# A change to a kernel

A Trainium2 kernel in Tile. Each change is traced through the code before it is run; then its result is given, and at the end why.

## The inputs

From the reference program:

~~~python
D_MODEL = 1024
BATCH = 1
SEQ = 256
DEPTH = 2
N_A_LAYERS = DEPTH // 2
N_B_LAYERS = DEPTH - N_A_LAYERS
HEAD_DIM = 64
SB_HEADS = D_MODEL // HEAD_DIM
SWA_Q_HEADS = D_MODEL // HEAD_DIM
SWA_KV_HEADS = 4
SWA_GROUP = SWA_Q_HEADS // SWA_KV_HEADS
WINDOW = 128
Q_BLOCK = 128
D_FF = 2816
ROPE_THETA = 10000.0
RMS_EPS = 1e-6
FFN_RES_SCALE = 0.5
kernel_name = "yoco_stickbreak_swa_sink_macaron"
_drawn_inputs = setup_inputs
def setup_inputs(seed: int = 0) -> dict:
    key = jax.random.key(seed)
    ks = jax.random.split(key, 20)
    f32 = jnp.float32
    def w(k, shape, fan_in):
        return jax.random.normal(k, shape, f32) * (fan_in ** -0.5)
    def gain(k, shape):
        return 1.0 + 0.02 * jax.random.normal(k, shape, f32)
    return {
        "x": jax.random.normal(ks[0], (BATCH, SEQ, D_MODEL), f32),
        "ffn1_norm": gain(ks[1], (DEPTH, D_MODEL)),
        "ffn1_w_in": w(ks[2], (DEPTH, D_MODEL, 2 * D_FF), D_MODEL),
        "ffn1_w_out": w(ks[3], (DEPTH, D_FF, D_MODEL), D_FF),
        "mix_norm": gain(ks[4], (DEPTH, D_MODEL)),
        "ffn2_norm": gain(ks[5], (DEPTH, D_MODEL)),
        "ffn2_w_in": w(ks[6], (DEPTH, D_MODEL, 2 * D_FF), D_MODEL),
        "ffn2_w_out": w(ks[7], (DEPTH, D_FF, D_MODEL), D_FF),
        "sb_w_qkv": w(ks[8], (N_A_LAYERS, D_MODEL, 3 * SB_HEADS * HEAD_DIM), D_MODEL),
        "sb_w_o": w(ks[9], (N_A_LAYERS, SB_HEADS * HEAD_DIM, D_MODEL), SB_HEADS * HEAD_DIM),
        "kv_norm": gain(ks[10], (D_MODEL,)),
        "kv_w": w(ks[11], (D_MODEL, 2 * SWA_KV_HEADS * HEAD_DIM), D_MODEL),
        "swa_w_q": w(ks[12], (N_B_LAYERS, D_MODEL, SWA_Q_HEADS * HEAD_DIM), D_MODEL),
        "swa_sinks": 0.5 * jax.random.normal(ks[13], (N_B_LAYERS, SWA_Q_HEADS), f32),
        "swa_w_o": w(ks[14], (N_B_LAYERS, SWA_Q_HEADS * HEAD_DIM, D_MODEL), SWA_Q_HEADS * HEAD_DIM),
        "final_norm": gain(ks[15], (D_MODEL,)),
    }
def setup_inputs(seed=0):
    import zlib
    import numpy as np
    out = dict(_drawn_inputs(seed))
    spreads = {}
    factors = {'ffn1_norm': 4.679,
     'mix_norm': 4.036,
     'ffn2_norm': 5.643,
     'kv_norm': 8.0,
     'swa_sinks': 31.089,
     'final_norm': 8.177}
    for name, (base, spread) in spreads.items():
        noise = np.random.default_rng([zlib.crc32(name.encode()), seed]).standard_normal(out[name].shape)
        drawn = base * np.exp(spread * noise) if base else spread * noise
        out[name] = __import__('jax').numpy.asarray(drawn.astype(out[name].dtype))
    for name, factor in factors.items():
        out[name] = (out[name] * factor).astype(out[name].dtype)
    return out
~~~

## The kernel

This version passes the check below. Lines that stand in the diff are not repeated here, as marked.

~~~python
from contextlib import ExitStack
import concourse.bass as bass
import concourse.tile as tile
from concourse import bass_utils, mybir
from concourse.masks import make_identity
from concourse._compat import with_exitstack
F32 = mybir.dt.float32
F32R = mybir.dt.float32r
BF16 = mybir.dt.bfloat16
AF = mybir.ActivationFunctionType
ALU = mybir.AluOpType
AX = mybir.AxisListType
P = 128
D = 1024
KD = D // P
NT = 2
S = NT * P
DFF = 2816
KF = DFF // P
HD = 64
H = 16
# ... lines 22 to 28 stand in the diff
    tc: tile.TileContext,
    x, ffn1_norm, ffn1_w_in, ffn1_w_out, mix_norm, ffn2_norm, ffn2_w_in, ffn2_w_out,
    sb_w_qkv, sb_w_o, kv_norm, kv_w, swa_w_q, swa_sinks, swa_w_o, final_norm,
    rope, out,
):
    nc = tc.nc
    PE, ACT, DVE, POOL = nc.tensor, nc.scalar, nc.vector, nc.gpsimd
    def sb(name, bufs, **kw):
        return ctx.enter_context(tc.tile_pool(name=name, bufs=bufs, **kw))
    const = sb("const", 1)
    hpool = sb("hpool", 1)
    npool = sb("npool", 2)
    xtp = sb("xtp", 1)
    rawp = sb("rawp", 3)
    pairp = sb("pairp", 5)
    kvp = sb("kvp", 1)
    psum = sb("psum", 3, space=bass.MemoryType.PSUM)
    def big(name):
# ... lines 47 to 52 stand in the diff
        hi = pairp.tile([P, a, b], F32R, name="w_hi", tag="hi")
        lo = pairp.tile([P, a, b], F32R, name="w_lo", tag="lo")
        st = a // pieces
        for i in range(0, a, st):
            sl = slice(i, i + st)
# ... lines 58 to 72 stand in the diff
    POOL.tensor_copy(out=identb, in_=ident)
    mhalf = const.tile([P, 1], F32, name="mhalf")
    POOL.memset(mhalf, -0.5)
    def triangle(name, base, sign, value, dt):
        f = const.tile([P, P], F32, name=name + "_f", tag="tri_f", bufs=2)
        POOL.memset(f, 0.0)
        POOL.affine_select(out=f, in_=f, compare_op=ALU.is_ge, fill=value, base=base,
                           pattern=[[-sign, P]], channel_multiplier=sign)
        m = const.tile([P, P], dt, name=name)
        POOL.tensor_copy(out=m, in_=f)
        return m
    mask_sb = triangle("mask_sb", -1, -1, NEG, BF16)
    mask_own = triangle("mask_own", 0, 1, NEG, BF16)
    mask_prev = triangle("mask_prev", -1, -1, NEG, BF16)
    ntri = triangle("ntri", -1, -1, -1.0, F32R)
    onesf = const.tile([P, P], F32, name="onesf", tag="tri_f", bufs=2)
# ... lines 89 to 98 stand in the diff
            sl = slice(j * 512, (j + 1) * 512)
            junk = npool.tile([P, 512], BF16, name="junk", tag="junk", bufs=1)
            ACT.activation(out=junk, in_=h[t][:, sl], func=AF.Square, scale=1.0 / 32.0,
                           accum_out=ssq[:, j:j + 1])
        base = npool.tile([P, 1], F32, name="base", tag="base", bufs=4)
        DVE.scalar_tensor_tensor(out=base, in0=ssq[:, 0:1], scalar=EPS, in1=ssq[:, 1:2],
                                 op0=ALU.add, op1=ALU.add)
        rstd = npool.tile([P, 1], F32, name="rstd", tag="rstd", bufs=4)
        POOL.tensor_tensor(out=rstd, in0=base, in1=mhalf, op=ALU.pow)
        return rstd
    def scaled(t, rstd, g):
        xn = npool.tile([P, D], F32, name="xn", tag="xn")
        for j in range(2):
            sl = slice(j * 512, (j + 1) * 512)
            DVE.scalar_tensor_tensor(out=xn[:, sl], in0=h[t][:, sl], scalar=rstd, in1=g[:, sl],
                                     op0=ALU.mult, op1=ALU.mult)
        return xn
# ... lines 116 to 147 stand in the diff
            ts_ = slice(t * P, (t + 1) * P)
# ... lines 149 to 289 stand in the diff
        DVE.tensor_mul(out=tmp[:, :, 0:32], in0=src[:, :, 32:64], in1=sin[:, :, 0:32])
        DVE.tensor_mul(out=tmp[:, :, 32:64], in0=src[:, :, 0:32], in1=sin[:, :, 32:64])
        DVE.tensor_mul(out=dst, in0=src, in1=cos)
# ... lines 293 to 432 stand in the diff
def _rope():
    import numpy as np
    half = HD // 2
    inv = (10000.0 ** (-np.arange(half, dtype=np.float64) / half)).astype(np.float32)
    ang = (np.arange(S, dtype=np.float32)[:, None] * inv[None, :]).astype(np.float64)
    cos = np.concatenate([np.cos(ang)] * 2, axis=1)
    sin = np.concatenate([-np.sin(ang), np.sin(ang)], axis=1)
    return np.ascontiguousarray(np.stack([cos, sin, cos / 8, sin / 8], axis=1).astype(np.float32))
def kernel(**inputs):
    import numpy as _np
    import concourse.bacc as _bacc
    import concourse.tile as _tile
    from concourse import mybir as _mybir
    from concourse.bass_utils import run_bass_kernel_spmd as _run
    nc = _bacc.Bacc("TRN2", target_bir_lowering=False, num_devices=1)
    arrays, args = {}, []
    given = [(name, inputs[name]) for name in _INS] + [("rope", _rope())]
    for name, a in given:
        a = _np.ascontiguousarray(a)
        arrays[f"in_{name}_dram"] = a
        args.append(nc.dram_tensor(f"in_{name}_dram", a.shape, _mybir.dt.from_np(a.dtype), kind="ExternalInput").ap())
    for i, (shape, dtype) in enumerate(_OUTS):
        dt = _mybir.dt.from_np(_np.dtype(dtype))
        args.append(nc.dram_tensor(f"out_{i}_dram", shape, dt, kind="ExternalOutput").ap())
    with _tile.TileContext(nc) as tc:
        kernel_body(tc, *args)
    r = _run(nc, [arrays], core_ids=[0])
    return r.results[0]["out_0_dram"]
~~~

## The check

Each version is built for the chip and then run in the instruction-level simulator with its race detector on. The run must end, and the outputs must be finite and agree with the reference within bounds. A version can fail by a data race, a semaphore race, a deadlock, NaN or inf, wrong values, a read of memory that it has not written, or a refusal by the build. The simulator fills memory that was never written with NaN and refuses most reads of bytes that still belong to an earlier tile. Tile gives a tile its slot at its first write; tiles of one tag take their slots in the order in which the code first writes them, while other ready work may be reordered; a deadlock over slots is found when the kernel is built.

## Change 1, to the kernel above

~~~diff
--- before.py
+++ after.py
@@ -22,7 +22,9 @@
 KVH = 4
 EPS = 1e-6
 NEG = -1.0e30
-TAIL = 6
+AHEAD = 3000
+ORDER_FFN = [(t, [k]) for k in range(KF - 6) for t in range(NT)] + [(t, list(range(KF - 6, KF))) for t in range(NT)]
+ORDER_O = [(0, [0, 1, 2, 3, 4, 5]), (1, [0, 1]), (0, [6, 7]), (1, [2, 3, 4, 5, 6, 7])]
 @with_exitstack
 def kernel_body(
     ctx: ExitStack,
@@ -47,6 +49,41 @@
         return psum.tile([P, 2, 512], F32, name=name, tag="big", bufs=3)
     def tp(name):
         return psum.tile([P, 512], F32, name=name, tag="tp", bufs=2)
+    class Weave:
+        def __init__(self):
+            self.time, self.chains, self.inside = 0.0, [], False
+        def spend(self, ns):
+            self.time += ns
+            if not self.inside:
+                for c in list(self.chains):
+                    while c in self.chains and c[0] <= self.time:
+                        self.step(c)
+        def step(self, c):
+            was, self.inside = self.inside, True
+            try:
+                with tc.high_priority(offset=AHEAD):
+                    c[0] = self.time + next(c[1])
+            except StopIteration:
+                self.chains.remove(c)
+            self.inside = was
+        def start(self, gen):
+            c = [self.time, gen]
+            self.chains.append(c)
+            self.step(c)
+            return c
+        def wait(self, *cs):
+            while any(c in self.chains for c in cs):
+                c = min(self.chains, key=lambda c: c[0])
+                self.time = max(self.time, c[0])
+                self.step(c)
+        def until(self, *cs):
+            while any(c in self.chains for c in cs):
+                yield 200
+    weave = Weave()
+    def mm(ps, lhsT, rhs, start, stop, passes=1):
+        PE.matmul(ps, lhsT=lhsT, rhs=rhs, start=start, stop=stop, skip_group_check=True)
+    def cols(n, passes=1):
+        weave.spend(passes * max(n, 256) / 2.4)
     def weights(src, a, b, pieces=2):
         raw = rawp.tile([P, a, b], F32, name="raw", tag="raw")
         nc.sync.dma_start(out=raw, in_=src)
@@ -58,15 +95,14 @@
             ACT.copy(out=hi[:, sl], in_=raw[:, sl])
             DVE.tensor_sub(out=lo[:, sl], in0=raw[:, sl], in1=hi[:, sl].bitcast(F32))
         return hi, lo
-    h = []
-    for t in range(NT):
-        ht = hpool.tile([P, D], F32, name=f"h{t}")
-        nc.scalar.dma_start(out=ht, in_=x[0, t * P:(t + 1) * P, :])
-        h.append(ht)
     def gain(vec):
         g = npool.tile([P, D], F32, name="gain", tag="gain")
         nc.scalar.dma_start(out=g, in_=vec.unsqueeze(0).to_broadcast([P, D]))
         return g
+    h = [hpool.tile([P, D], F32, name=f"h{t}") for t in range(NT)]
+    nc.sync.dma_start(out=h[0], in_=x[0, 0:P, :])
+    g_first = npool.tile([P, D], F32, name="gain", tag="gain")
+    nc.sync.dma_start(out=g_first, in_=ffn1_norm[0].unsqueeze(0).to_broadcast([P, D]))
     ident = const.tile([P, P], F32, name="ident")
     make_identity(nc, ident)
     identb = const.tile([P, P], BF16, name="identb")
@@ -89,10 +125,6 @@
     POOL.memset(onesf, -1.0)
     nones = const.tile([P, P], F32R, name="nones")
     POOL.tensor_copy(out=nones, in_=onesf)
-    sinks = const.tile([P, H], F32, name="sinks")
-    nc.scalar.dma_start(out=sinks, in_=swa_sinks[0].unsqueeze(0).to_broadcast([P, H]))
-    rp = const.tile([P, NT, 4, HD], F32, name="rp")
-    nc.scalar.dma_start(out=rp, in_=rope.rearrange("(t p) c d -> p t c d", p=P))
     def rstd_of(t):
         ssq = npool.tile([P, 2], F32, name="ssq", tag="ssq", bufs=4)
         for j in range(2):
@@ -116,32 +148,53 @@
     def split_to(hi, lo, src):
         ACT.copy(out=hi, in_=src)
         DVE.tensor_sub(out=lo, in0=src, in1=hi.bitcast(F32))
+    def transposes(ps, srcs):
+        for i, src in enumerate(srcs):
+            PE.transpose(out=ps[:, i * P:(i + 1) * P], in_=src, identity=ident)
+            cols(P)
+    def quarters(ps):
+        return ps.rearrange("p (a b) -> p a b", a=4)
     def transposed(t, xn, xh, xl):
         ts_ = slice(t * P, (t + 1) * P)
         for j in range(2):
             ps = tp("xT_ps")
-            for i in range(4):
-                k = 4 * j + i
-                PE.transpose(out=ps[:, i * P:(i + 1) * P], in_=xn[:, k * P:(k + 1) * P], identity=ident)
-            split_to(xh[:, 4 * j:4 * j + 4, ts_], xl[:, 4 * j:4 * j + 4, ts_],
-                     ps.rearrange("p (a b) -> p a b", a=4))
+            transposes(ps, [xn[:, k * P:(k + 1) * P] for k in range(4 * j, 4 * j + 4)])
+            split_to(xh[:, 4 * j:4 * j + 4, ts_], xl[:, 4 * j:4 * j + 4, ts_], quarters(ps))
     def mm3(ps, lh, ll, rh, rl, first, last):
-        PE.matmul(ps, lhsT=lh, rhs=rh, start=first, stop=False, skip_group_check=True)
-        PE.matmul(ps, lhsT=lh, rhs=rl, start=False, stop=False, skip_group_check=True)
-        PE.matmul(ps, lhsT=ll, rhs=rh, start=False, stop=last, skip_group_check=True)
+        mm(ps, lh, rh, first, False)
+        mm(ps, lh, rl, False, False)
+        mm(ps, ll, rh, False, last)
+        cols(ps.shape[-1], 3)
     def new_xT(pool, name):
-        return (pool.tile([P, KD, S], F32R, name=name + "_h"),
-                pool.tile([P, KD, S], F32R, name=name + "_l"))
-    def out_proj(ah, al, nk, w, scale, after):
+        return (pool.tile([P, KD, S], F32R, name=name + "_h", bufs=1),
+                pool.tile([P, KD, S], F32R, name=name + "_l", bufs=1))
+    def by_k(w):
+        return w.rearrange("(k p) n -> p k n", p=P)
+    def weights512(wv, c):
+        return [weights(wv[:, 4 * i:4 * i + 4, c:c + 512], 4, 512) for i in range(2)]
+    def dense512(ps, t, xT_, w):
+        xh, xl = xT_
+        ts_ = slice(t * P, (t + 1) * P)
+        for k in range(KD):
+            wh, wl = w[k // 4]
+            mm3(ps, xh[:, k, ts_], xl[:, k, ts_], wh[:, k % 4], wl[:, k % 4], k == 0, k == KD - 1)
+    def dense_T(ps, pairs, fs, xT_):
+        xh, xl = xT_
+        for j, (wh, wl) in enumerate(pairs):
+            for k in range(KD):
+                mm3(ps[:, j * S:(j + 1) * S], wh[:, k, fs], wl[:, k, fs], xh[:, k], xl[:, k],
+                    j == 0 and k == 0, k == KD - 1)
+    def out_proj(ah, al, nk, w, scale, after, order, ready=None):
         acc = [None, None]
         wt = {}
-        wv = w.rearrange("(k p) n -> p k n", p=P)
-        def load(k):
+        wv = by_k(w)
+        def mms(t, k):
             if k not in wt:
                 hi, lo = weights(wv[:, k:k + 2, :], 2, D)
                 for i in range(2):
                     wt[k + i] = (hi[:, i], lo[:, i])
-        def mms(t, k):
+            if ready:
+                weave.wait(*ready(k))
             if acc[t] is None:
                 acc[t] = big(f"acc{t}")
             wh, wl = wt[k]
@@ -149,141 +202,149 @@
             for j in range(2):
                 ns = slice(j * 512, (j + 1) * 512)
                 mm3(acc[t][:, j], ah[:, k, ts_], al[:, k, ts_], wh[:, ns], wl[:, ns], k == 0, k == nk - 1)
-        tail = nk - TAIL
-        for k in range(tail):
-            load(k)
-            for t in range(NT):
-                mms(t, k)
-        for k in range(tail, nk):
-            load(k)
-        for t in range(NT):
-            for k in range(tail, nk):
-                mms(t, k)
+        def finish(t):
             for j in range(2):
                 sl = slice(j * 512, (j + 1) * 512)
                 DVE.scalar_tensor_tensor(out=h[t][:, sl], in0=acc[t][:, j], scalar=scale, in1=h[t][:, sl],
                                          op0=ALU.mult, op1=ALU.add)
-            after(t)
-    def ffn(pool, xT, w_in, w_out, after):
-        xh, xl = xT
+            yield from after(t)
+        chains = []
+        for t, ks in order:
+            for k in ks:
+                mms(t, k)
+            if ks[-1] == nk - 1:
+                chains.append(weave.start(finish(t)))
+        return chains
+    def ffn(pool, xT_, made, w_in, w_out, after):
         hh = pool.tile([P, KF, S], F32R, name="hT_h")
         hl = pool.tile([P, KF, S], F32R, name="hT_l")
-        wv = w_in.rearrange("(k p) n -> p k n", p=P)
-        gw = [weights(wv[:, 4 * i:4 * i + 4, 0:512], 4, 512) for i in range(2)]
-        uw = [weights(wv[:, 4 * i:4 * i + 4, DFF:DFF + 512], 4, 512) for i in range(2)]
-        for t in range(NT):
+        wv = by_k(w_in)
+        gw = weights512(wv, 0)
+        uw = weights512(wv, DFF)
+        def act(t, ps):
             ts_ = slice(t * P, (t + 1) * P)
-            ps = big("gu")
-            for j, w in enumerate((gw, uw)):
-                for k in range(KD):
-                    wh, wl = w[k // 4]
-                    mm3(ps[:, j], xh[:, k, ts_], xl[:, k, ts_], wh[:, k % 4], wl[:, k % 4], k == 0, k == KD - 1)
             sg = pool.tile([P, 512], F32, name="sg0", tag="sg0", bufs=1)
             ACT.activation(out=sg, in_=ps[:, 0], func=AF.Silu)
             DVE.tensor_mul(out=sg, in0=sg, in1=ps[:, 1])
+            yield 2200
             tps = tp("hT_ps")
-            for i in range(4):
-                PE.transpose(out=tps[:, i * P:(i + 1) * P], in_=sg[:, i * P:(i + 1) * P], identity=ident)
-            split_to(hh[:, 0:4, ts_], hl[:, 0:4, ts_], tps.rearrange("p (a b) -> p a b", a=4))
-        for c in range(512, DFF, 256):
-            gh, gl = weights(wv[:, :, c:c + 256], KD, 256)
-            uh, ul = weights(wv[:, :, DFF + c:DFF + c + 256], KD, 256)
+            transposes(tps, [sg[:, i * P:(i + 1) * P] for i in range(4)])
+            split_to(hh[:, 0:4, ts_], hl[:, 0:4, ts_], quarters(tps))
+        for t in range(NT):
+            weave.wait(made[t])
+            ps = big("gu")
+            dense512(ps[:, 0], t, xT_, gw)
+            dense512(ps[:, 1], t, xT_, uw)
+            c = weave.start(act(t, ps))
+        for i in range(512, DFF, 256):
+            pairs = (weights(wv[:, :, i:i + 256], KD, 256), weights(wv[:, :, DFF + i:DFF + i + 256], KD, 256))
             for b in range(2):
-                f = c // P + b
-                fs = slice(b * P, (b + 1) * P)
+                f = i // P + b
                 ps = tp("gu_ps")
-                for j, (wh, wl) in enumerate(((gh, gl), (uh, ul))):
-                    o = ps[:, j * S:(j + 1) * S]
-                    for k in range(KD):
-                        mm3(o, wh[:, k, fs], wl[:, k, fs], xh[:, k], xl[:, k], j == 0 and k == 0, k == KD - 1)
+                dense_T(ps, pairs, slice(b * P, (b + 1) * P), xT_)
                 sg = pool.tile([P, S], F32, name="sg", tag="sg", bufs=2)
                 ACT.activation(out=sg, in_=ps[:, 0:S], func=AF.Silu)
                 DVE.tensor_mul(out=sg, in0=sg, in1=ps[:, S:2 * S])
                 split_to(hh[:, f], hl[:, f], sg)
-        out_proj(hh, hl, KF, w_out, 0.5, after)
+        weave.wait(c)
+        return out_proj(hh, hl, KF, w_out, 0.5, after, ORDER_FFN)
     xT = new_xT(xtp, "xT")
     def norm_into(g, xT_):
         def after(t):
-            transposed(t, scaled(t, rstd_of(t), g), *xT_)
+            xn = scaled(t, rstd_of(t), g)
+            yield 4500
+            transposed(t, xn, *xT_)
+            yield 1600
         return after
     def av(ops, par, w, v):
         rs = slice(par * HD, (par + 1) * HD)
         for i in range(2):
             vs = v(i)
-            PE.matmul(ops[rs, i * S:(i + 1) * S], lhsT=vs[0], rhs=w[:, i * S:(i + 1) * S],
-                      start=(i == 0), stop=False, skip_group_check=True)
-            PE.matmul(ops[rs, i * S + P:(i + 1) * S], lhsT=vs[1],
-                      rhs=w[:, 512 + i * P:512 + (i + 1) * P], start=False, stop=(i == 1),
-                      skip_group_check=True)
-    def stick_breaking(pool, oh, ol):
-        xh, xl = xT
-        wv = sb_w_qkv[0].rearrange("(k p) n -> p k n", p=P)
-        vw = [[weights(wv[:, 4 * i:4 * i + 4, 2 * D + 512 * j:2 * D + 512 * (j + 1)], 4, 512) for i in range(2)]
-              for j in range(2)]
-        v = []
-        for t in range(NT):
-            ts_ = slice(t * P, (t + 1) * P)
-            ps = big("v_ps")
-            for j in range(2):
-                for k in range(KD):
-                    wh, wl = vw[j][k // 4]
-                    mm3(ps[:, j], xh[:, k, ts_], xl[:, k, ts_], wh[:, k % 4], wl[:, k % 4], k == 0, k == KD - 1)
-            vt = pool.tile([P, D], F32, name=f"v{t}", bufs=1)
-            ACT.copy(out=vt[:, 0:512], in_=ps[:, 0])
-            DVE.tensor_copy(out=vt[:, 512:D], in_=ps[:, 1])
-            v.append(vt)
+            mm(ops[rs, i * S:(i + 1) * S], vs[0], w[:, i * S:(i + 1) * S], i == 0, False)
+            mm(ops[rs, i * S + P:(i + 1) * S], vs[1], w[:, 512 + i * P:512 + (i + 1) * P], False, i == 1)
+            cols(384, 4)
+    def two(ap):
+        return ap.rearrange("p (i q) -> p i q", i=2)
+    def twice(m):
+        return m.unsqueeze(1).to_broadcast([P, 2, P])
+    def stick_breaking(pool, oh, ol, made):
+        wv = by_k(sb_w_qkv[0])
+        v = [pool.tile([P, D], F32, name=f"v{t}", bufs=1) for t in range(NT)]
+        table = []
+        def values(j):
+            w = weights512(wv, 2 * D + 512 * j)
+            for t in range(NT):
+                weave.wait(made[t])
+                ps = tp("v_ps")
+                dense512(ps, t, xT, w)
+                ACT.copy(out=v[t][:, 512 * j:512 * (j + 1)], in_=ps)
+        ops = [None] * 4
+        def heads(g, par, qT, kT):
+            n = 2 * g + par
+            yield 700
+            if n >= 2:
+                yield from weave.until(chains[n - 2])
+            rs = slice(par * HD, (par + 1) * HD)
+            z = big("z")
+            for i in range(2):
+                mm(z[:, 0, i * S:(i + 1) * S], kT[rs, i, 0:P], qT[rs, i, :], i == 0, False)
+            for i in range(2):
+                mm(z[:, 1, i * P:(i + 1) * P], kT[rs, i, P:S], qT[rs, i, P:S], i == 0, False)
+            mm(two(z[:, 0])[:, :, 0:P], identb, twice(mask_sb), False, False)
+            mm(two(z[:, 1, 0:S]), identb, twice(mask_sb), False, True)
+            cols(768, 4)
+            cols(512)
+            zf = z.rearrange("p a b -> p (a b)")[:, 0:768]
+            e = pool.tile([P, 768], F32, name="e")
+            if not table:
+                table.append(tc.keep_in_program_order(ACT.preload_act_table_set("natural_log_exp_and_others")))
+            ACT.activation(out=e, in_=zf, func=AF.Abs)
+            with tc.issue_after(table[0].ins):
+                ACT.activation(out=e, in_=e, func=AF.Exp, scale=-1.0)
+            ACT.activation(out=e, in_=e, func=AF.Ln, bias=1.0)
+            DVE.scalar_tensor_tensor(out=e, in0=zf, scalar=0.0, in1=e, op0=ALU.max, op1=ALU.add)
+            sh = pool.tile([P, 768], F32R, name="sp_h")
+            sl = pool.tile([P, 768], F32R, name="sp_l")
+            DVE.tensor_copy(out=sh, in_=e)
+            DVE.tensor_sub(out=sl, in0=e, in1=sh.bitcast(F32))
+            yield 6000
+            for s_ in (sh, sl):
+                mm(z[:, 0], ntri, s_[:, 0:512], False, False)
+                mm(two(z[:, 0])[:, :, P:S], nones, two(s_[:, 512:768]), False, s_ is sl)
+                mm(z[:, 1, 0:S], ntri, s_[:, 512:768], False, s_ is sl)
+                cols(1024)
+            ACT.activation(out=e, in_=zf, func=AF.Exp)
+            yield 1500
+            if par == 0:
+                ops[g] = tp("o_ps")
+            else:
+                yield from weave.until(chains[n - 1])
+            av(ops[g], par, e, lambda i: [v[t][:, (4 * g + 2 * i + par) * HD:(4 * g + 2 * i + par + 1) * HD]
+                                          for t in range(NT)])
+            if par == 1:
+                split_to(oh[:, 2 * g:2 * g + 2], ol[:, 2 * g:2 * g + 2], two(ops[g]))
+                yield 1500
+        chains = []
+        values(0)
         for g in range(4):
-            qh, ql = weights(wv[:, :, 256 * g:256 * (g + 1)], KD, 256)
-            kh, kl = weights(wv[:, :, D + 256 * g:D + 256 * (g + 1)], KD, 256)
+            if g == 3:
+                values(1)
+            pairs = (weights(wv[:, :, 256 * g:256 * (g + 1)], KD, 256),
+                     weights(wv[:, :, D + 256 * g:D + 256 * (g + 1)], KD, 256))
             qT = pool.tile([P, 2, S], F32, name="qT")
             kT = pool.tile([P, 2, S], F32, name="kT")
             for b in range(2):
-                fs = slice(b * P, (b + 1) * P)
                 ps = tp("qk_ps")
-                for j, (wh, wl) in enumerate(((qh, ql), (kh, kl))):
-                    o = ps[:, j * S:(j + 1) * S]
-                    for k in range(KD):
-                        mm3(o, wh[:, k, fs], wl[:, k, fs], xh[:, k], xl[:, k], j == 0 and k == 0, k == KD - 1)
+                dense_T(ps, pairs, slice(b * P, (b + 1) * P), xT)
                 ACT.mul(out=qT[:, b], in_=ps[:, 0:S], mul=0.125)
                 DVE.tensor_copy(out=kT[:, b], in_=ps[:, S:2 * S])
-            ops = tp("o_ps")
             for par in range(2):
-                rs = slice(par * HD, (par + 1) * HD)
-                z = big("z")
-                for i in range(2):
-                    PE.matmul(z[:, 0, i * S:(i + 1) * S], lhsT=kT[rs, i, 0:P], rhs=qT[rs, i, :],
-                              start=(i == 0), stop=False, skip_group_check=True)
-                for i in range(2):
-                    PE.matmul(z[:, 1, i * P:(i + 1) * P], lhsT=kT[rs, i, P:S], rhs=qT[rs, i, P:S],
-                              start=(i == 0), stop=False, skip_group_check=True)
-                mb = mask_sb.unsqueeze(1).to_broadcast([P, 2, P])
-                z0 = z[:, 0].rearrange("p (i q) -> p i q", i=2)
-                z1 = z[:, 1, 0:S].rearrange("p (i q) -> p i q", i=2)
-                PE.matmul(z0[:, :, 0:P], lhsT=identb, rhs=mb, start=False, stop=False, skip_group_check=True)
-                PE.matmul(z1, lhsT=identb, rhs=mb, start=False, stop=True, skip_group_check=True)
-                zf = z.rearrange("p a b -> p (a b)")[:, 0:768]
-                e = pool.tile([P, 768], F32, name="e")
-                ACT.activation(out=e, in_=zf, func=AF.Abs)
-                ACT.activation(out=e, in_=e, func=AF.Exp, scale=-1.0)
-                ACT.activation(out=e, in_=e, func=AF.Ln, bias=1.0)
-                DVE.scalar_tensor_tensor(out=e, in0=zf, scalar=0.0, in1=e, op0=ALU.max, op1=ALU.add)
-                sh = pool.tile([P, 768], F32R, name="sp_h")
-                sl = pool.tile([P, 768], F32R, name="sp_l")
-                DVE.tensor_copy(out=sh, in_=e)
-                DVE.tensor_sub(out=sl, in0=e, in1=sh.bitcast(F32))
-                for s_ in (sh, sl):
-                    last = s_ is sl
-                    PE.matmul(z[:, 0], lhsT=ntri, rhs=s_[:, 0:512], start=False, stop=False, skip_group_check=True)
-                    PE.matmul(z0[:, :, P:S], lhsT=nones, rhs=s_[:, 512:768].rearrange("p (i q) -> p i q", i=2),
-                              start=False, stop=last, skip_group_check=True)
-                    PE.matmul(z[:, 1, 0:S], lhsT=ntri, rhs=s_[:, 512:768], start=False, stop=last,
-                              skip_group_check=True)
-                ACT.activation(out=e, in_=zf, func=AF.Exp)
-                def vof(i):
-                    hd = 4 * g + 2 * i + par
-                    return [v[t][:, hd * HD:(hd + 1) * HD] for t in range(NT)]
-                av(ops, par, e, vof)
-            split_to(oh[:, 2 * g:2 * g + 2], ol[:, 2 * g:2 * g + 2], ops.rearrange("p (a b) -> p a b", a=2))
+                chains.append(None)
+                chains[-1] = weave.start(heads(g, par, qT, kT))
+        return chains
+    def delayed(ns, gen):
+        yield ns
+        yield from gen
     def rotary(dst, tmp, src, t, table, nh):
         cos = rp[:, t, table].unsqueeze(1).to_broadcast([P, nh, HD])
         sin = rp[:, t, table + 1].unsqueeze(1).to_broadcast([P, nh, HD])
@@ -293,140 +354,171 @@
         DVE.tensor_add(out=dst, in0=dst, in1=tmp)
     kT_s = kvp.tile([P, KVH, S], F32, name="kT_s")
     v_s = kvp.tile([P, NT, KVH * HD], F32, name="v_s")
-    def shared_kv(pool, xkv):
-        xh, xl = xkv
-        wv = kv_w.rearrange("(k p) n -> p k n", p=P)
-        w = [weights(wv[:, 4 * i:4 * i + 4, :], 4, 512) for i in range(2)]
-        for t in range(NT):
-            ts_ = slice(t * P, (t + 1) * P)
-            ps = tp("kv_ps")
-            for k in range(KD):
-                wh, wl = w[k // 4]
-                mm3(ps, xh[:, k, ts_], xl[:, k, ts_], wh[:, k % 4], wl[:, k % 4], k == 0, k == KD - 1)
+    def shared_kv(pool, xkv, made):
+        w = weights512(by_k(kv_w), 0)
+        def keys(t, ps):
             ACT.copy(out=v_s[:, t], in_=ps[:, 256:512])
             kr = pool.tile([P, KVH, 2, HD], F32, name="kr")
             tmp = pool.tile([P, KVH, HD], F32, name="kr_t")
             rotary(kr[:, :, 0, :], tmp, ps[:, 0:256].rearrange("p (n d) -> p n d", n=KVH), t, 0, KVH)
             DVE.tensor_copy(out=kr[:, :, 1, :], in_=kr[:, :, 0, :])
+            yield 2500
             tps = tp("kT_ps")
-            for g in range(KVH):
-                PE.transpose(out=tps[:, g * P:(g + 1) * P], in_=kr[:, g].rearrange("p a d -> p (a d)"),
-                             identity=ident)
-            ACT.copy(out=kT_s[:, :, ts_], in_=tps.rearrange("p (a b) -> p a b", a=KVH))
-    def sliding_window(pool, oh, ol):
-        xh, xl = xT
-        wv = swa_w_q[0].rearrange("(k p) n -> p k n", p=P)
-        qw = [[weights(wv[:, 4 * i:4 * i + 4, 512 * j:512 * (j + 1)], 4, 512) for i in range(2)] for j in range(2)]
+            transposes(tps, [kr[:, g].rearrange("p a d -> p (a d)") for g in range(KVH)])
+            ACT.copy(out=kT_s[:, :, t * P:(t + 1) * P], in_=quarters(tps))
+        chains = []
+        for t in range(NT):
+            weave.wait(made[t])
+            ps = tp("kv_ps")
+            dense512(ps, t, xkv, w)
+            chains.append(weave.start(keys(t, ps)))
+        return chains
+    def sliding_window(pool, oh, ol, made):
+        wv = by_k(swa_w_q[0])
+        qw = [weights512(wv, 512 * j) for j in range(2)]
         qT = pool.tile([P, KD, S], F32, name="qT_s", bufs=1)
+        own, prev = twice(mask_own), twice(mask_prev)
+        def queries(j, t, ps):
+            qr = pool.tile([P, 8, HD], F32, name="qr")
+            tmp = pool.tile([P, 8, HD], F32, name="qr_t")
+            rotary(qr, tmp, ps.rearrange("p (n d) -> p n d", n=8), t, 2, 8)
+            yield 3000
+            tps = tp("qT_ps")
+            transposes(tps, [qr[:, 2 * i:2 * i + 2].rearrange("p a d -> p (a d)") for i in range(4)])
+            ACT.copy(out=qT[:, 4 * j:4 * j + 4, t * P:(t + 1) * P], in_=quarters(tps))
+            yield 800
+        ops = [None] * 4
+        pts = {}
+        def heads(g, par, qs):
+            n = 2 * g + par
+            yield from weave.until(*qs)
+            while n >= 2 and n - 2 not in pts:
+                yield 200
+            rs = slice(par * HD, (par + 1) * HD)
+            z = big("zs")
+            for i in range(2):
+                mm(z[:, 0, i * S:(i + 1) * S], qT[rs, 2 * g + i, P:S], kT_s[rs, g, :], i == 0, False)
+            for i in range(2):
+                mm(z[:, 1, i * P:(i + 1) * P], qT[rs, 2 * g + i, 0:P], kT_s[rs, g, 0:P], i == 0, False)
+            z0, z1 = two(z[:, 0]), two(z[:, 1, 0:S])
+            mm(z0[:, :, 0:P], identb, prev, False, False)
+            mm(z0[:, :, P:S], identb, own, False, True)
+            mm(z1, identb, own, False, True)
+            cols(768, 4)
+            cols(768)
+            sk = sinks[:, 4 * g + par:4 * g + par + 3:2].unsqueeze(1).to_broadcast([P, 2, 2])
+            m = pool.tile([P, 2, 2], F32, name="m")
+            DVE.tensor_reduce(out=m[:, 0], in_=z0, op=ALU.max, axis=AX.X)
+            DVE.tensor_reduce(out=m[:, 1], in_=z1, op=ALU.max, axis=AX.X)
+            DVE.tensor_tensor(out=m, in0=m, in1=sk, op=ALU.max)
+            nm = pool.tile([P, 2, 2], F32, name="nm")
+            DVE.tensor_scalar(out=nm, in0=m, scalar1=-1.0, scalar2=None, op0=ALU.mult)
+            es = pool.tile([P, 2, 2], F32, name="es")
+            DVE.tensor_sub(out=es, in0=sk, in1=m)
+            sm = pool.tile([P, 2, 2], F32, name="sm")
+            e = pool.tile([P, 768], F32, name="es_p")
+            views = [(0, i, z0[:, i], e[:, i * S:(i + 1) * S]) for i in range(2)]
+            views += [(1, i, z1[:, i], e[:, 512 + i * P:512 + (i + 1) * P]) for i in range(2)]
+            for a, i, src, dst in views:
+                ACT.activation(out=dst, in_=src, func=AF.Exp, bias=nm[:, a, i:i + 1],
+                               accum_out=sm[:, a, i:i + 1])
+            ACT.activation(out=es, in_=es, func=AF.Exp)
+            DVE.tensor_add(out=sm, in0=sm, in1=es)
+            DVE.reciprocal(out=sm, in_=sm)
+            for a, i, src, dst in views:
+                DVE.tensor_scalar(out=dst, in0=dst, scalar1=sm[:, a, i:i + 1], scalar2=None, op0=ALU.mult)
+            yield 5500
+            pt = big("pt")
+            for i in range(2):
+                q0 = slice(512 + i * P, 512 + (i + 1) * P)
+                k0, k1 = slice(i * S, i * S + P), slice(i * S + P, (i + 1) * S)
+                PE.transpose(out=pt[:, 0, k0], in_=e[:, q0], identity=ident)
+                PE.transpose(out=pt[:, 0, k1], in_=e[:, k0], identity=ident)
+                PE.transpose(out=pt[:, 1, i * P:(i + 1) * P], in_=e[:, k1], identity=ident)
+                cols(768)
+            w = pool.tile([P, 768], F32, name="ws")
+            ACT.copy(out=w[:, 0:512], in_=pt[:, 0])
+            DVE.tensor_copy(out=w[:, 512:768], in_=pt[:, 1, 0:S])
+            pts[n] = True
+            yield 1300
+            if par == 0:
+                ops[g] = tp("os_ps")
+            else:
+                yield from weave.until(chains[n - 1])
+            av(ops[g], par, w, lambda i: [v_s[:, t, g * HD:(g + 1) * HD] for t in range(NT)])
+            if par == 1:
+                split_to(oh[:, 2 * g:2 * g + 2], ol[:, 2 * g:2 * g + 2], two(ops[g]))
+                yield 1500
+        qs = {}
+        chains = []
         for j in range(2):
             for t in range(NT):
-                ts_ = slice(t * P, (t + 1) * P)
+                weave.wait(made[t])
                 ps = tp("q_ps")
-                for k in range(KD):
-                    wh, wl = qw[j][k // 4]
-                    mm3(ps, xh[:, k, ts_], xl[:, k, ts_], wh[:, k % 4], wl[:, k % 4], k == 0, k == KD - 1)
-                qr = pool.tile([P, 8, HD], F32, name="qr")
-                tmp = pool.tile([P, 8, HD], F32, name="qr_t")
-                rotary(qr, tmp, ps.rearrange("p (n d) -> p n d", n=8), t, 2, 8)
-                tps = tp("qT_ps")
-                for i in range(4):
-                    PE.transpose(out=tps[:, i * P:(i + 1) * P],
-                                 in_=qr[:, 2 * i:2 * i + 2].rearrange("p a d -> p (a d)"), identity=ident)
-                ACT.copy(out=qT[:, 4 * j:4 * j + 4, ts_], in_=tps.rearrange("p (a b) -> p a b", a=4))
-            for g in (2 * j, 2 * j + 1):
-                ops = tp("os_ps")
-                for par in range(2):
-                    rs = slice(par * HD, (par + 1) * HD)
-                    z = big("zs")
-                    for i in range(2):
-                        PE.matmul(z[:, 0, i * S:(i + 1) * S], lhsT=qT[rs, 2 * g + i, P:S], rhs=kT_s[rs, g, :],
-                                  start=(i == 0), stop=False, skip_group_check=True)
-                    for i in range(2):
-                        PE.matmul(z[:, 1, i * P:(i + 1) * P], lhsT=qT[rs, 2 * g + i, 0:P], rhs=kT_s[rs, g, 0:P],
-                                  start=(i == 0), stop=False, skip_group_check=True)
-                    z0 = z[:, 0].rearrange("p (i s) -> p i s", i=2)
-                    z1 = z[:, 1, 0:S].rearrange("p (i s) -> p i s", i=2)
-                    own = mask_own.unsqueeze(1).to_broadcast([P, 2, P])
-                    prev = mask_prev.unsqueeze(1).to_broadcast([P, 2, P])
-                    PE.matmul(z0[:, :, 0:P], lhsT=identb, rhs=prev, start=False, stop=False, skip_group_check=True)
-                    PE.matmul(z0[:, :, P:S], lhsT=identb, rhs=own, start=False, stop=True, skip_group_check=True)
-                    PE.matmul(z1, lhsT=identb, rhs=own, start=False, stop=True, skip_group_check=True)
-                    hA = 4 * g + par
-                    sk = sinks[:, hA:hA + 3:2]
-                    m = pool.tile([P, 2, 2], F32, name="m")
-                    DVE.tensor_reduce(out=m[:, 0], in_=z0, op=ALU.max, axis=AX.X)
-                    DVE.tensor_reduce(out=m[:, 1], in_=z1, op=ALU.max, axis=AX.X)
-                    sk2 = sk.unsqueeze(1).to_broadcast([P, 2, 2])
-                    DVE.tensor_tensor(out=m, in0=m, in1=sk2, op=ALU.max)
-                    nm = pool.tile([P, 2, 2], F32, name="nm")
-                    DVE.tensor_scalar(out=nm, in0=m, scalar1=-1.0, scalar2=None, op0=ALU.mult)
-                    es = pool.tile([P, 2, 2], F32, name="es")
-                    DVE.tensor_sub(out=es, in0=sk2, in1=m)
-                    ACT.activation(out=es, in_=es, func=AF.Exp)
-                    sm = pool.tile([P, 2, 2], F32, name="sm")
-                    e = pool.tile([P, 768], F32, name="es_p")
-                    views = [(0, i, z0[:, i], e[:, i * S:(i + 1) * S]) for i in range(2)]
-                    views += [(1, i, z1[:, i], e[:, 512 + i * P:512 + (i + 1) * P]) for i in range(2)]
-                    for a, i, src, dst in views:
-                        ACT.activation(out=dst, in_=src, func=AF.Exp, bias=nm[:, a, i:i + 1],
-                                       accum_out=sm[:, a, i:i + 1])
-                    DVE.tensor_add(out=sm, in0=sm, in1=es)
-                    DVE.reciprocal(out=sm, in_=sm)
-                    for a, i, src, dst in views:
-                        DVE.tensor_scalar(out=dst, in0=dst, scalar1=sm[:, a, i:i + 1], scalar2=None, op0=ALU.mult)
-                    pt = big("pt")
-                    for i in range(2):
-                        PE.transpose(out=pt[:, 0, i * S:i * S + P], in_=e[:, 512 + i * P:512 + (i + 1) * P],
-                                     identity=ident)
-                        PE.transpose(out=pt[:, 0, i * S + P:(i + 1) * S], in_=e[:, i * S:i * S + P], identity=ident)
-                        PE.transpose(out=pt[:, 1, i * P:(i + 1) * P], in_=e[:, i * S + P:(i + 1) * S],
-                                     identity=ident)
-                    w = pool.tile([P, 768], F32, name="ws")
-                    ACT.copy(out=w[:, 0:512], in_=pt[:, 0])
-                    DVE.tensor_copy(out=w[:, 512:768], in_=pt[:, 1, 0:S])
-                    av(ops, par, w, lambda i: [v_s[:, t, g * HD:(g + 1) * HD] for t in range(NT)])
-                split_to(oh[:, 2 * g:2 * g + 2], ol[:, 2 * g:2 * g + 2], ops.rearrange("p (a b) -> p a b", a=2))
+                dense512(ps, t, xT, qw[j])
+                qs[j, t] = weave.start(queries(j, t, ps))
+            for n in range(4 * j, 4 * j + 4):
+                chains.append(None)
+                chains[-1] = weave.start(heads(n // 2, n % 2, (qs[j, 0], qs[j, 1])))
+        return chains
     def phase(fn, bufs=2):
         with tc.tile_pool(name="phase", bufs=bufs, reuse_waits="tile") as pool:
-            fn(pool)
+            return fn(pool)
     def one(pool, name):
         return pool.tile([P, KD, S], F32R, name=name, bufs=1)
-    first = norm_into(gain(ffn1_norm[0]), xT)
-    for t in range(NT):
-        first(t)
-    g_next = gain(mix_norm[0])
-    phase(lambda pool: ffn(pool, xT, ffn1_w_in[0], ffn1_w_out[0], norm_into(g_next, xT)), 1)
+    first = norm_into(g_first, xT)
+    nc.sync.dma_start(out=h[1], in_=x[0, P:S, :])
+    made = [weave.start(first(t)) for t in range(NT)]
+    sinks = const.tile([P, H], F32, name="sinks")
+    rp = const.tile([P, NT, 4, HD], F32, name="rp")
+    def ffn1_a(pool):
+        def after(t):
+            yield from norm_into(g, xT)(t)
+        g = gain(mix_norm[0])
+        return ffn(pool, xT, made, ffn1_w_in[0], ffn1_w_out[0], norm_into(g, xT))
+    made = phase(ffn1_a, 1)
+    nc.scalar.dma_start(out=sinks, in_=swa_sinks[0].unsqueeze(0).to_broadcast([P, H]))
+    nc.scalar.dma_start(out=rp, in_=rope.rearrange("(t p) c d -> p t c d", p=P))
     def mix_a(pool):
         oh, ol = one(pool, "o_h"), one(pool, "o_l")
         g = gain(ffn2_norm[0])
-        stick_breaking(pool, oh, ol)
-        out_proj(oh, ol, KD, sb_w_o[0], 1.0, norm_into(g, xT))
-    phase(mix_a)
+        chains = stick_breaking(pool, oh, ol, made)
+        return out_proj(oh, ol, KD, sb_w_o[0], 1.0, norm_into(g, xT), ORDER_O, lambda k: chains[2 * (k // 2):2 * (k // 2) + 2])
+    made = phase(mix_a)
     g_ffn, g_kv = gain(ffn1_norm[1]), gain(kv_norm)
     rs = {}
     def after_a(t):
         rs[t] = rstd_of(t)
-        transposed(t, scaled(t, rs[t], g_ffn), *xT)
-    phase(lambda pool: ffn(pool, xT, ffn2_w_in[0], ffn2_w_out[0], after_a), 1)
+        xn = scaled(t, rs[t], g_ffn)
+        yield 4500
+        transposed(t, xn, *xT)
+        yield 1600
+    made = phase(lambda pool: ffn(pool, xT, made, ffn2_w_in[0], ffn2_w_out[0], after_a), 1)
     def kv(pool):
         xkv = new_xT(pool, "xkv")
-        for t in range(NT):
-            transposed(t, scaled(t, rs[t], g_kv), *xkv)
-        shared_kv(pool, xkv)
+        def into(t):
+            xn = scaled(t, rs[t], g_kv)
+            yield 1500
+            transposed(t, xn, *xkv)
+            yield 1600
+        weave.wait(*made)
+        weave.wait(*shared_kv(pool, xkv, [weave.start(into(t)) for t in range(NT)]))
     phase(kv, 1)
     g_mix = gain(mix_norm[1])
-    phase(lambda pool: ffn(pool, xT, ffn1_w_in[1], ffn1_w_out[1], norm_into(g_mix, xT)), 1)
+    made = phase(lambda pool: ffn(pool, xT, made, ffn1_w_in[1], ffn1_w_out[1], norm_into(g_mix, xT)), 1)
     def mix_b(pool):
         oh, ol = one(pool, "o_h"), one(pool, "o_l")
         g = gain(ffn2_norm[1])
-        sliding_window(pool, oh, ol)
-        out_proj(oh, ol, KD, swa_w_o[0], 1.0, norm_into(g, xT))
-    phase(mix_b)
+        chains = sliding_window(pool, oh, ol, made)
+        return out_proj(oh, ol, KD, swa_w_o[0], 1.0, norm_into(g, xT), ORDER_O, lambda k: chains[2 * (k // 2):2 * (k // 2) + 2])
+    made = phase(mix_b)
     g_fin = gain(final_norm)
     def finish(t):
         xn = scaled(t, rstd_of(t), g_fin)
         nc.sync.dma_start(out=out[0, t * P:(t + 1) * P, :], in_=xn)
-    phase(lambda pool: ffn(pool, xT, ffn2_w_in[1], ffn2_w_out[1], finish), 1)
+        return
+        yield
+    weave.wait(*phase(lambda pool: ffn(pool, xT, made, ffn2_w_in[1], ffn2_w_out[1], finish), 1))
 _INS = ['x', 'ffn1_norm', 'ffn1_w_in', 'ffn1_w_out', 'mix_norm', 'ffn2_norm', 'ffn2_w_in', 'ffn2_w_out',
         'sb_w_qkv', 'sb_w_o', 'kv_norm', 'kv_w', 'swa_w_q', 'swa_sinks', 'swa_w_o', 'final_norm']
 _OUTS = [((1, S, D), 'float32')]
~~~

### Trace

1. Hunks in order.
- Constants: `TAIL` goes; `AHEAD`, `ORDER_FFN`, `ORDER_O` arrive.
- `Weave`, `mm`, `cols`: Python-side emission clock. Chains are emitted inside `tc.high_priority`.
- Loads: `h[0]`, `g_first`, `h[1]` go to the sync queue; `sinks` and `rp` move after the first ffn.
- `transposes`, `quarters`, `dense512`, `dense_T`: factored matmuls, tags "tp" and "big".
- `out_proj`: visits (t, k) by an order list; `finish` becomes a chain.
- `ffn`: `act(t)` becomes a chain; it waits on `made`.
- `stick_breaking`: heads become chains; V is made in two halves by `values(0)` and `values(1)`; `v_ps` moves to "tp"; a table preload is added.
- `shared_kv`, `sliding_window`: chains likewise, with a `pts` gate.
- Driver: phases return chains into `made`.

2. Order lists. KF = 22, so `ORDER_FFN` covers k = 0..15 for both t, then 16..21 for each t. `ks[-1] == nk - 1` fires once per t, at 21. `ORDER_O` gives t=0 the k values 0..5 then 6,7, and t=1 the values 0,1 then 2..7. Every k occurs once per t. A load happens at even k only (0, 2, 4, 6), and `wt[k + i]` supplies the odd ones. Pairs held together: four, against `pairp` with 5. The ffn tail holds three. Both close.

3. PSUM. "big" is 3 × 2 banks and "tp" 2 × 1, eight in all, as before. Could `ops[g]` and `ops[g+1]` hold both "tp" slots while a `qk_ps` waits? The release of `ops[g]` needs only `heads(g, 1)`, whose inputs are `z`, `e` and `v`. None is a later "tp" tile for g = 0, and other ready work may be reordered around the waiting `qk_ps`. No cycle there.

4. Weave mechanics. `c[0] = self.time + next(c[1])` reads the time before the step runs, so a delay counts from the step's start. `spend` adds time inside a chain too, but steps chains only when `inside` is False. `until` yields 200, which exceeds the current time, so the loop in `spend` ends. `chains.append(None)` precedes `chains[-1] = weave.start(...)`; only entries n-1 and n-2 are read, and they are set. Closes.

5. ffn's final `weave.wait(c)` names only the t=1 chain. Is the t=0 chain done? It is due 2200 ns after its start, while t=1's two `dense512` calls spend 2·8·640 = 10240 ns. `hh[:, 0:4]` of both t is therefore written before `out_proj`. Closes.

6. Chains surviving their phase pool: after the first step of `finish`, what remains is `transposed`, which uses `xn` (npool), psum and `xT`. None belongs to the phase pool. The `scaled` call that reads `g` is emitted in that same first step, so the gain slots release without a cycle. `xn` has two slots for t = 0, 1, and the kv phase waits on `made` before scaling again. Closes.

7. V in `stick_breaking`. Who writes each byte of `v[t]`? `ACT.copy(out=v[t][:, 512 * j:512 * (j + 1)], in_=ps)`: `values(0)` writes columns 0..511 and `values(1)` writes 512..1023. `values(0)` runs before the g loop. `values(1)` runs under `if g == 3:`, after the heads of g = 2 have been started.
The reader is `v[t][:, (4 * g + 2 * i + par) * HD:...]`. For g = 0, columns 0..255; g = 1, 256..511; g = 2, 512..767; g = 3, 768..1023. So g = 2 reads the second half. Do its `av` calls come after both copies of `values(1)`?

8. The clock for g = 0. Stage A (z matmuls) spends 1280 + 213 = 1493; stage B spends 853; `av` spends 1280. Main work per g is `dense_T` twice: 32 units of 320 ns. With chains 0 and 1 started at 0, due 700:
- at 960 chain 0 does A (due 6960), time 2453; chain 1 does A (due 8453), time 3946.
- at 7146 chain 0 does B (due 8646), time 7999.
- at 8639 chain 1 does B (due 10139), time 9492.
- at 9812 chain 0 does `av`; at 11092 chain 1 does `av`, due 12592; it ends at 12692, unit 17 of 32.
Both heads are finished before the g = 1 heads start, and the pattern repeats during g = 2's projections. When chains 4 and 5 start, chains 2 and 3 have ended, so `until(chains[n - 2])` holds nothing back.

9. The clock for g = 2, set to 0 at the start of chains 4 and 5. Next in the main flow is `values(1)`: per t, eight units of 640 ns, then the copy.
- unit 2, time 1280: chain 4 does A (due 7280), time 2773; chain 5 does A (due 8773), time 4267.
- unit 7, time 7467: chain 4 does B (due 8967), time 8320.
- unit 8, time 8960: chain 5 does B (due 10460), time 9813. The t=0 copy into `v[0][:, 512:1024]` is emitted.
- t=1, unit 1, time 10453: chain 4 is due. It runs `av(ops[2], 0, e, ...)`, whose lambda gives `v[t][:, 512:576]` and `v[t][:, 640:704]` for both t.
The t=1 copy is emitted only after unit 8 of t=1. The matmul with `vs[1]` = `v[1][:, 512:576]` therefore stands in the program before any write of those bytes. Chain 5 follows at once, at 11733, reading `v[1][:, 576:640]` too. The margin is seven units, so rounding does not matter.

10. Could a dependency rescue the order? Tile derives its edges from accesses as traced. A read traced before the write gets no edge from it; instead the later copy must wait for the read. `v[1]` has its slot already, from `values(0)`'s write of columns 0..511, so nothing postpones the read. Columns 512.. of that slot hold either bytes of the earlier ffn phase pool or unwritten memory. The read is of bytes this tile never wrote, on every schedule.

11. The rest, briefly. In `sliding_window`, `heads` waits on `(qs[j, 0], qs[j, 1])`, and j = 0 covers `qT` k = 0..3, which is g = 0 and 1. That is right. `kT_s` and `v_s` are complete through `weave.wait(*shared_kv(...))`. `out_proj` waits on `chains[2 * (k // 2):...]`, the pair that writes `oh[:, k]`. `sinks` and `rp` are loaded before the kv and mix_b phases read them. The preload and `issue_after` builder internals are not printed; nothing printed makes them fail.

12. Weighing. Slots, orders and phase lifetimes close. The one fault is `values(1)` placed at g = 3 although g = 2 already needs columns 512..767, and by the emission clock its `av` precedes the `v[1]` copy. It is certain and is met in the first mixer. The expected first failure is a read of memory never written by this tile or still belonging to an earlier one; NaN downstream would be the secondary form.

Verdict before the run: it reads memory that it has not written, or goes out of bounds (chance of passing: 4 in 100).

### Result

The version read memory that it had not written, or went out of bounds.

~~~text
RuntimeError: Attempt to read data for sbuf tensor v1_1864 (id: 178) accessed memory that's potentially conflicting with
  - hT_l_162 (line 220, id: 42)
~~~

## Trying a fix

Steps 7, 9 and 10 already found this fault. `v1` in the message is `v[1]`, whose columns from 512 on are still unwritten when the g = 2 `av` reads them; `hT_l` is the earlier ffn tile in those bytes. `if g == 3:` set it off; `values(1)` must precede the g = 2 heads.

~~~diff
--- before.py
+++ after.py
@@ -328,5 +328,5 @@
         values(0)
         for g in range(4):
-            if g == 3:
+            if g == 2:
                 values(1)
             pairs = (weights(wv[:, :, 256 * g:256 * (g + 1)], KD, 256),
~~~

Both `values(1)` copies now stand in the program before chains 4 and 5 start, so columns 512 to 1023 are written before any reader. The heads of g = 0 and 1 need only columns 0 to 511. The g = 1 heads now overlap `values(1)`; `v_ps` and `o_ps` fit the two "tp" slots, since the copy frees `v_ps` without needing `o_ps`. The main risk is a later fault in mixer B that the first stop hid. Chance of passing: 86 in 100.

The patched version passed the check.

The run confirms that calling `values(1)` at `g == 2` is enough for the check; the patched version was not run on a chip. It cures the fault and keeps the split of V, but gives up overlapping `values(1)` with the g = 2 heads. "`values(1)` must precede the g = 2 heads" is too strict: only their `av` reads V. A gate in `heads` that holds back `av` until `values(1)` has been emitted would meet the rule as well.

## Why change 1 failed

Tile orders a read only behind writes already traced, as step 10 derives from how accesses become edges. Change 1 calls `values(1)` only after the g = 2 heads have been started, and the `Weave` clock emits their `av` before the t=1 copy of the second half. The original kernel was protected by making all of V before its g loop. A chip would be harmed (not run): by the code, the matmul takes stale bytes as V and heads come out wrong.

The trace in hindsight. The trace's forecast was right: step 7 set out the column ranges, and step 9 decided the case by placing `av` before the t=1 copy. Recounted, chain 4 misses unit 8 by under 7 ns (8960 against a due time of 8966.67), which settles only which tile is named. The seven-unit lead over the t=1 copy holds.
Step 2 is false in "Pairs held together: four": `(1, [0, 1])` ends pair 0 before `(0, [6, 7])` loads pair 6, so three are live.
Step 10 left open what the bytes held; the result settles it. The patched version moves the call ahead of the heads, so the case no longer turns on the clock.

To carry over. When production of a tile is split into parts, check for each consumer's range that the part writing it is emitted before the read, since Tile orders a read only behind writes already traced. For a generator that a clock steps, the step that holds the read is the one to check.
